# A change to a kernel

A Trainium2 kernel in Tile for eight cores. Each change is traced through the code before it is run; then its result is given, and at the end why.

## The inputs

From the reference program:

~~~python
D_MODEL = 1024
BATCH = 1
SEQ = 256
DEPTH = 2
CHUNK = 64
Q_BLOCK = 128
EPS = 1e-6
A_HEADS = 4
A_DK = 64
A_DV = 2 * A_DK
B_HEADS = 4
B_DH = 64
IDX_HEADS = 8
IDX_DIM = 32
DSA_TOPK_MAX = 256
C_HEADS = 4
C_Q_LORA = 256
C_KV_LORA = 128
C_NOPE = 32
C_ROPE = 16
C_DV = 64
ROPE_THETA = 10000.0
REL_BUCKETS = 32
REL_MAX_DIST = 128
N_GROUPS = 4
EXPERTS_PER_GROUP = 8
N_EXPERTS = N_GROUPS * EXPERTS_PER_GROUP
TOP_K_IN_GROUP = 2
D_EXPERT = 512
MOE_BLOCK = 256
IN_SPLITS = (A_HEADS * 2 * A_DK, A_HEADS * 2 * A_DK, A_HEADS * A_DV,
             B_HEADS * B_DH, B_HEADS * B_DH, B_HEADS * B_DH,
             IDX_HEADS * IDX_DIM, IDX_DIM, IDX_HEADS,
             C_Q_LORA, C_KV_LORA, C_ROPE)
D_IN = sum(IN_SPLITS)
D_MIX = A_HEADS * A_DV + B_HEADS * B_DH + C_HEADS * C_DV
kernel_name = "hymba_style_diff_dsa_mla_hiermoe"
_drawn_inputs = setup_float32
def setup_float32(seed: int = 0) -> dict:
    key = jax.random.key(0)
    ks = jax.random.split(key, 24)
    f32 = jnp.float32
    def nrm(k, shape, scale):
        return jax.random.normal(k, shape, f32) * scale
    def gain(k, shape):
        return 1.0 + 0.02 * jax.random.normal(k, shape, f32)
    return {
        "x": nrm(ks[0], (BATCH, SEQ, D_MODEL), 1.0),
        "w_in": nrm(ks[1], (DEPTH, D_MODEL, D_IN), D_MODEL ** -0.5),
        "w_out": nrm(ks[2], (DEPTH, D_MIX, D_MODEL), D_MIX ** -0.5),
        "norm_mix": gain(ks[3], (DEPTH, D_MODEL)),
        "norm_ffn": gain(ks[4], (DEPTH, D_MODEL)),
        "rel_bias": nrm(ks[5], (REL_BUCKETS, A_HEADS + B_HEADS), 0.5),
        "lam_q1": nrm(ks[6], (DEPTH, A_DK), 0.1),
        "lam_k1": nrm(ks[7], (DEPTH, A_DK), 0.1),
        "lam_q2": nrm(ks[8], (DEPTH, A_DK), 0.1),
        "lam_k2": nrm(ks[9], (DEPTH, A_DK), 0.1),
        "diff_subln": gain(ks[10], (DEPTH, A_DV)),
        "mla_q_norm": gain(ks[11], (DEPTH, C_Q_LORA)),
        "mla_kv_norm": gain(ks[12], (DEPTH, C_KV_LORA)),
        "w_uq": nrm(ks[13], (DEPTH, C_Q_LORA, C_HEADS * (C_NOPE + C_ROPE)), C_Q_LORA ** -0.5),
        "w_ukv": nrm(ks[14], (DEPTH, C_KV_LORA, C_HEADS * (C_NOPE + C_DV)), C_KV_LORA ** -0.5),
        "w_group": nrm(ks[15], (DEPTH, D_MODEL, N_GROUPS), D_MODEL ** -0.5),
        "b_group": nrm(ks[16], (DEPTH, N_GROUPS), 0.01),
        "w_expert": nrm(ks[17], (DEPTH, D_MODEL, N_EXPERTS), D_MODEL ** -0.5),
        "b_expert": nrm(ks[18], (DEPTH, N_EXPERTS), 0.01),
        "w_gate": nrm(ks[19], (DEPTH, N_EXPERTS, D_MODEL, D_EXPERT), D_MODEL ** -0.5),
        "w_up": nrm(ks[20], (DEPTH, N_EXPERTS, D_MODEL, D_EXPERT), D_MODEL ** -0.5),
        "w_down": nrm(ks[21], (DEPTH, N_EXPERTS, D_EXPERT, D_MODEL), D_EXPERT ** -0.5),
        "norm_final": gain(ks[22], (D_MODEL,)),
    }
def setup_float32(seed=0):
    import zlib
    import numpy as np
    out = dict(_drawn_inputs(seed))
    spreads = {}
    factors = {'mla_q_norm': 4.51,
     'mla_kv_norm': 3.78,
     'b_group': 4.081,
     'b_expert': 3.679,
     'norm_final': 8.009,
     'lam_q2': 4.663}
    for name, (base, spread) in spreads.items():
        noise = np.random.default_rng([zlib.crc32(name.encode()), seed]).standard_normal(out[name].shape)
        drawn = base * np.exp(spread * noise) if base else spread * noise
        out[name] = __import__('jax').numpy.asarray(drawn.astype(out[name].dtype))
    for name, factor in factors.items():
        out[name] = (out[name] * factor).astype(out[name].dtype)
    return out
def setup_inputs():
    return {k: jnp.asarray(v).astype(jnp.bfloat16) for k, v in setup_float32(0).items()}
~~~

## The kernel

This version passes the check below. Parts that the changes do not touch are left out, as marked.

~~~python
import math
import numpy as np
import ml_dtypes
from concourse import mybir
import concourse.bass as bass
import concourse.tile as tile
BF = mybir.dt.bfloat16
F32 = mybir.dt.float32
HF = mybir.dt.float16
I32 = mybir.dt.int32
Op = mybir.AluOpType
AF = mybir.ActivationFunctionType
AX = mybir.AxisListType
GROUPS = [list(range(8))]
NEG = -1.0e30
EPS = 1e-6
RING = 14
def input_shard_spec():
    ax = ("core_a", "core_b", "hbm")
    return {
        "w_gate": (None, ax, None, None),
        "w_up": (None, ax, None, None),
        "w_down": (None, ax, None, None),
    }
def _bucket(rel):
    half, exact = 16, 8
    ret = np.where(rel > 0, half, 0)
    n = np.abs(rel)
    nf = np.maximum(n, 1).astype(np.float32)
    large = exact + (
        np.log(nf / np.float32(exact)).astype(np.float32) / np.float32(math.log(128 / exact)) * np.float32(half - exact)
    ).astype(np.int32)
    large = np.minimum(large, half - 1)
    return ret + np.where(n < exact, n, large)
# ... lines 35 to 67 left out
def kernel(tc, ins, outs):
# ... lines 69 to 73 left out
    pid = nc.sync.partition_id()
    half, hd = pid % 2, pid // 2
# ... lines 76 to 78 left out
    with contextlib.ExitStack() as st:
        cst = st.enter_context(tc.sbuf_pool(name="cst", bufs=1))
        wp = st.enter_context(tc.sbuf_pool(name="wp", bufs=1))
        ring = st.enter_context(tc.sbuf_pool(name="ring", bufs=RING))
        wk = st.enter_context(tc.sbuf_pool(name="wk", bufs=1))
        w2 = st.enter_context(tc.sbuf_pool(name="w2", bufs=1))
        psp = st.enter_context(tc.psum_pool(name="psp", bufs=8))
        dr = st.enter_context(tc.tile_pool(name="dr", bufs=1, space=bass.MemoryType.DRAM))
        def bank(shape=(128, 512), dt=F32):
            return psp.tile(list(shape), dt, name="bank", tag="bank")
        def warm(n, behind=None):
            w = bank()
            if behind is not None:
                nc.tensor.matmul(w[0:32, 0:32], lhsT=onesf[0:32, 0:32], rhs=behind, start=True, stop=True)
            for _ in range(n):
                nc.tensor.matmul(w[:, :], lhsT=cb[:, 0:128], rhs=cb[:, 0:512], start=True, stop=True)
        dep = mybir.DependencyInfo(mybir.DependencyClass.Sync, mybir.DependencyReason.DATA)
        chain = []
        last = {}
        holds = []
        def after(inst, prev):
            if prev is not None:
                tc.add_manual_dep(inst.ins, prev.ins.name, dep, reason="pool order")
            return inst
        def chained(out, in_, us=1.6):
            d = nc.sync.dma_start(out=out, in_=in_)
            fly = 0.0
            for i in range(len(chain) - 1, -1, -1):
                fly += chain[i][1]
                if fly >= 4.4:
                    tc.add_manual_dep(d.ins, chain[i][0].ins.name, dep, reason="pace")
                    break
            for h in holds:
                tc.add_manual_dep(d.ins, h[0].ins.name, dep, reason="behind the exchange")
                h[1] -= us
            while holds and holds[0][1] <= 0:
                holds.pop(0)
            chain.append((d, us))
        def hold(inst):
            holds.append([inst, 4.5])
        ET = mybir.EngineType
        st.enter_context(tc.manual_schedule(engines={ET.PE, ET.Activation, ET.DVE}))
        def plain(o, i, us=0.0):
            return nc.sync.dma_start(out=o, in_=i)
        x = ins["x"]
        xt = wk.tile([128, 2, 1024], BF, name="xt", tag="bigx")
        for j in range(2):
            plain(xt[:, j, :], x[0][128 * j : 128 * j + 128, :])
        cf = cst.tile([128, packed.shape[1]], F32, name="cf")
        nc.scalar.dma_start(out=cf[:], in_=dconst[:, :])
        cb = cf[:].bitcast(BF)
        C = {k: cb[:, o : o + n] for k, (o, n) in coff.items()}
        ident = C["ident"]
        ropek = cf[:, packed.shape[1] - 64 :].rearrange("p (j f) -> p j f", j=2)
        gbf = cst.tile([128, 5, 8], BF, name="gbf")
        nc.scalar.dma_start(out=gbf[:, 0:2, :], in_=ins["norm_mix"][:, :].rearrange("l (p k) -> p l k", k=8))
        gst = cst.tile([8, 128], BF, name="gst")
# ... lines 136 to 139 left out
        mhalf = cst.tile([128, 4], F32, name="mhalf")
        nc.gpsimd.memset(mhalf[:], -0.5)
        wexpt = cst.tile([128, 1], F32, name="wexpt")
        nc.scalar.activation(wexpt[:], mhalf[:, 0:1], AF.Exp)
        wz, wqk, wob, wuq, wukv, wr_b = {}, {}, {}, {}, {}, {}
        def attn_loads(l):
            wv = ins["w_in"][l].rearrange("(p k) f -> p k f", k=8)
            wz[l] = wp.tile([128, 8, 888], BF, name="wz", tag="wz")
            wqk[l] = wp.tile([128, 8, 384], BF, name="wqk", tag="wqk")
            wuq[l] = wp.tile([128, 2, 48], BF, name="wuq", tag="wuq")
            wukv[l] = wp.tile([128, 96], BF, name="wukv", tag="wukv")
            return [
                (wz[l][:, :, 0:296], wv[:, :, 2304:2600], 1.84),
                (wz[l][:, :, 296:696], wv[:, :, 2600:3000], 2.48),
                (wz[l][:, :, 696:824], wv[:, :, bass.ds(hd * 128 + 1024, 128)], 1.46),
                (wqk[l][:, :, 128:256], wv[:, :, bass.ds(hd * 128 + 512, 128)], 1.46),
                (wqk[l][:, :, 0:128], wv[:, :, bass.ds(hd * 128, 128)], 1.46),
                (wuq[l][:], ins["w_uq"][l].rearrange("(k p) f -> p k f", p=128)[:, :, bass.ds(hd * 48, 48)], 0.14),
                (wukv[l][:], ins["w_ukv"][l][:, bass.ds(hd * 96, 96)], 0.14),
                (wqk[l][:, :, 320:384], wv[:, :, bass.ds(hd * 64 + 1792, 64)], 0.73),
                (wqk[l][:, :, 256:320], wv[:, :, bass.ds(hd * 64 + 1536, 64)], 0.73),
                (wz[l][:, :, 824:888], wv[:, :, bass.ds(hd * 64 + 2048, 64)], 0.73),
            ]
        def load_out_weights(l):
            wob[l] = wp.tile([128, 2, 1024], BF, name="wob", tag="wob")
            chained(wob[l][:, 0, :], ins["w_out"][l][bass.ds(hd * 128, 128), :], 0.8)
            chained(wob[l][0:64, 1, :], ins["w_out"][l][bass.ds(hd * 64 + 512, 64), :], 0.4)
            chained(wob[l][64:128, 1, :], ins["w_out"][l][bass.ds(hd * 64 + 768, 64), :], 0.4)
            wr_b[l] = (wp.tile([128, 32], BF, name="wrg", tag="wrg"), wp.tile([128, 256], BF, name="wre", tag="wre"))
            chained(wr_b[l][0][:], ins["w_group"][l].rearrange("(p k) f -> p (k f)", k=8), 0.1)
            chained(wr_b[l][1][:], ins["w_expert"][l].rearrange("(p k) f -> p (k f)", k=8), 0.1)
        tab = cst.tile([32, 2], BF, name="tab")
        hc = cst.tile([128, 160], F32, name="hc")
        hot = cst.tile([32, 256], F32, name="hot")
        def load_tables():
            with nc.allow_non_contiguous_dma("tiny table columns"):
                plain(tab[:].unsqueeze(2), ins["rel_bias"][:, :].rearrange("b (g h) -> b g h", g=2)[:, :, bass.ds(hd, 1)])
            plain(hot[:], dhot[bass.ds(half, 1), :, :].rearrange("o p f -> (o p) f"))
            plain(hc[:], dhalf[bass.ds(half, 1), :, :].rearrange("o p f -> (o p) f"))
        loads0 = attn_loads(0)
        chained(*loads0[0])
        load_tables()
        for ld_ in loads0[1:]:
            chained(*ld_)
        maskt = hc[:, 0:128].bitcast(BF)
        oht = hot[:].bitcast(BF)
        ropeq = hc[:, 128:160]
        lamt = wk.tile([2, 4, 64], BF, name="lamt", tag="hh")
        rbias = cst.tile([32, 2, 40], BF, name="rbias")
        wik4, wkr, wuqg, wukvg = {}, {}, {}, {}
        identh = cst.tile([128, 128], HF, name="identh")
        gTm = cst.tile([128, 16], F32, name="gTm")
        g_mix = [gTm[:, 8 * l : 8 * l + 8] for l in range(2)]
        hT = wk.tile([128, 256, 8], HF, name="hT", tag="hT")
        junk = wk.tile([128, 2, 1024], BF, name="junk", tag="ypart")
        gT = cst.tile([128, 32], F32, name="gT")
        nc.vector.tensor_copy(gTm[:].rearrange("p (a k) -> p a k", k=8), gbf[:, 0:2, :])
        warm(5)
        ssx = [wk.tile([128, 1], F32, name=f"ssx{j}") for j in range(2)]
        rx = [wk.tile([128, 1], F32, name=f"rx{j}") for j in range(2)]
        rx2 = [wk.tile([128, 1], F32, name=f"rx2{j}") for j in range(2)]
        dgx = [wk.tile([128, 128], HF, name=f"dgx{j}") for j in range(2)]
# ... lines 202 to 208 left out
        wik4[0] = wk.tile([128, 8, 4, 32], BF, name="wik4", tag="xsel")
        nc.scalar.copy(wik4[0][:], wz[0][:, :, 256:288].unsqueeze(2).to_broadcast([128, 8, 4, 32]))
        nc.vector.tensor_scalar(dgx[0][:], identh[:], rx2[0][:], 0.0, Op.mult, Op.add)
        tpx = {}
        def xtrans(j, q4):
            tp = tpx[j, q4] = bank((128, 4, 128))
            for k in range(4):
                nc.tensor.matmul(tp[:, k, :], lhsT=xt[:, j, 4 * q4 + k :: 8], rhs=dgx[j][:], start=True, stop=True)
        def xevac(j, q4):
            nd = 4 if q4 == 0 else 2
            ks = slice(4 * q4, 4 * q4 + nd)
            nc.vector.tensor_tensor(
                hT[:, 128 * j : 128 * j + 128, ks].rearrange("p t k -> p k t"),
                tpx[j, q4][:, 0:nd, :],
                g_mix[0][:, ks].unsqueeze(2).to_broadcast([128, nd, 128]),
                Op.mult,
            )
            for k in range(nd, 4):
                kk = 4 * q4 + k
                nc.scalar.activation(hT[:, 128 * j : 128 * j + 128, kk], tpx[j, q4][:, k, :], AF.Identity, scale=g_mix[0][:, kk : kk + 1])
# ... lines 229 to 233 left out
        for i, n in enumerate(("lam_q1", "lam_k1", "lam_q2", "lam_k2")):
            after(nc.gpsimd.dma_start(out=lamt[:, i, :], in_=ins[n][:, :]), rxi)
        bp = bank((2, 512))
        nc.tensor.matmul(bp[:, :], lhsT=tab[:], rhs=oht, start=True, stop=True)
        bvt = cst.tile([2, 512], BF, name="bvt")
        nc.scalar.copy(bvt[:], bp[:, :])
        scr = dr.tile([2, 512], BF, name="scr")
        scri = after(nc.gpsimd.dma_start(out=scr[:, :], in_=bvt[:]), rxi)
# ... lines 242 to 249 left out
        iota1f = cst.tile([128, 32], F32, name="iota1f")
        onesf = cst.tile([128, 128], F32, name="onesf")
        iota32 = cst.tile([32, 32], F32, name="iota32")
        identf = cst.tile([128, 128], F32, name="identf")
        nc.gpsimd.memset(onesf[:], 1.0)
        oneh = cst.tile([128, 1], HF, name="oneh")
        nc.gpsimd.memset(oneh[:], 1.0)
        epst = cst.tile([128, 1], F32, name="epst")
        nc.gpsimd.memset(epst[:], EPS)
        lam_init = [0.8 - 0.6 * math.exp(-0.3 * l) for l in range(2)]
        nlam = cst.tile([128, 2], F32, name="nlam")
        lamb = cst.tile([128, 2], F32, name="lamb")
        for l in range(2):
            nc.gpsimd.memset(lamb[:, l : l + 1], -lam_init[l])
        g_sub = cst.tile([128, 2], F32, name="g_sub")
        rbf = cst.tile([32, 2, 40], F32, name="rbf")
        qsc = 48.0 ** -0.5
        xT = wk.tile([128, 8, 32], F32, name="xT0")
# ... lines 268 to 271 left out
        def late_loads(behind):
            for sl, n in ((slice(0, 4), "b_group"), (slice(8, 40), "b_expert")):
                after(nc.gpsimd.dma_start(out=rbias[:, :, sl], in_=ins[n][:, :].partition_broadcast(32)), behind)
        def later_constants():
            after(nc.gpsimd.tensor_copy(iota1f[:], C["iota1"]), last["rope"])
            after(nc.gpsimd.tensor_scalar(iota32[:], C["iota1"][0:32, :], -1.0, 0.0, Op.add, Op.add), last["rope"])
            after(nc.gpsimd.tensor_copy(identf[:], ident), last["rope"])
            for l in range(2):
                after(nc.gpsimd.tensor_scalar(g_sub[:, l : l + 1], gT[:, 24 + l : 25 + l], 1.0 - lam_init[l], 0.0, Op.mult, Op.add), last["rope"])
        lam_t = {}
        def lambdas0():
            lp = wk.tile([2, 2, 64], F32, name="lp", tag="xgf")
            ls = cst.tile([2, 2], F32, name="ls")
            for i in range(2):
                nc.vector.scalar_tensor_tensor(lp[:, i, :], lamt[:, 2 * i, :], 1.0, lamt[:, 2 * i + 1, :], Op.mult, Op.mult, accum_out=ls[:, i : i + 1])
            le = cst.tile([2, 2], F32, name="le")
            nc.scalar.activation(le[:], ls[:], AF.Exp)
            lam_t["le"] = le
        def lambdas1():
            le = lam_t["le"]
            ld = cst.tile([2, 2], F32, name="ld")
            nc.vector.scalar_tensor_tensor(ld[:], C["ident"][0:2, 0:2], le[:, 1:2], C["ident"][0:2, 0:2], Op.mult, Op.mult)
            ld2 = cst.tile([2, 2], F32, name="ld2")
            nc.vector.scalar_tensor_tensor(ld2[:], C["ident"][0:2, 0:2], le[:, 0:1], ld[:], Op.mult, Op.subtract)
            lam_t["ld2"] = ld2
        def lambdas2():
            pla = bank((128, 2))
            nc.tensor.matmul(pla[:, :], lhsT=onesf[0:2, :], rhs=lam_t["ld2"][:], start=True, stop=True)
            for l in range(2):
                nc.scalar.activation(nlam[:, l : l + 1], pla[:, l : l + 1], AF.Identity, scale=-1.0, bias=lamb[:, l : l + 1])
        def residual():
            nc.gpsimd.memset(rbias[:, :, 4:8], -3.0e38)
            after(nc.gpsimd.tensor_copy(rbf[:], rbias[:]), last["an"])
            tpo = bank((128, 8, 32), BF)
            for k in range(8):
                nc.tensor.transpose(tpo[:, k, :], xo[:, k::8], ident[0:32, 0:32])
            nc.scalar.copy(xT[:], tpo[:])
        xo = wk.tile([32, 1024], BF, name="xo", tag="xrow")
        plain(xo[:], x[0][bass.ds(pid * 32, 32), :])
        biasT = cst.tile([128, 2, 256], BF, name="biasT")
        biasA = cst.tile([128, 256], BF, name="biasA")
        wexp = {}
        pieces = ([], [])
        def load_expert(l, kind, e):
            t = ring.tile([128, 4096], BF, name="we", tag="we")
# ... lines 317 to 326 left out
            else:
                src = ins[kind][l, e].rearrange("(p k) f -> p (k f)", k=8)
                w = 2048 // n
                for i in range(2 * n):
                    pieces[0].append((t[:, w * i : w * i + w], src[:, w * i : w * i + w], 1.6 / n))
        def expert_loads(l, which):
            pieces[0].clear()
            pieces[1].clear()
            for k, e in which:
                load_expert(l, k, e)
            return pieces[0] + pieces[1]
        order = [(k, e) for k in ("w_gate", "w_up") for e in range(4)]
        down = [("w_down", e) for e in range(4)]
        def load_bias(prev):
            for i in range(2):
                v = scr[i, 16:272]
                v = bass.AP(v.tensor, v.offset, [[32, 8], [1, 16], [1, 256]])
                after(nc.gpsimd.dma_start(out=biasT[:, i, :], in_=v), prev)
        for p in expert_loads(0, order[:2]):
            chained(*p)
        load_out_weights(0)
        for p in expert_loads(0, order[2:]) + expert_loads(0, down):
            chained(*p)
        def softmax_rows(ps, pname):
            nm = w2.tile([128, 1], F32, name=pname + "nm")
            nc.vector.tensor_reduce(nm[:], ps, AX.X, Op.max, negate=True)
            pe = w2.tile([128, 256], HF, name=pname + "pe")
            sm = w2.tile([128, 1], F32, name=pname + "sm")
            nc.scalar.activation(pe[:], ps, AF.Exp, bias=nm[:], accum_out=sm[:])
            rs = w2.tile([128, 1], F32, name=pname + "rs")
            nc.vector.reciprocal(rs[:], sm[:])
            return pe, rs
        def transpose_p(src, name):
            tps = bank((128, 2, 128), HF)
            for j in range(2):
                nc.tensor.transpose(tps[:, j, :], src[:, 128 * j : 128 * j + 128], identh[:])
            o = w2.tile([128, 2, 128], HF, name=name)
            return tps, o
        def prep_index(l):
            wik4[l] = wk.tile([128, 8, 4, 32], BF, name="wik4", tag="xsel")
            nc.scalar.copy(wik4[l][:], wz[l][:, :, 256:288].unsqueeze(2).to_broadcast([128, 8, 4, 32]))
        def prep_rope(l, prev=None):
            wkr[l] = wk.tile([128, 8, 32], BF, name="wkr", tag="wkr")
            after(nc.gpsimd.tensor_copy(wkr[l][:, :, 0:16], wz[l][:, :, 680:696]), prev)
            after(nc.gpsimd.tensor_copy(wkr[l][:, :, 16:24], wz[l][:, :, 688:696]), prev)
            return after(nc.gpsimd.tensor_copy(wkr[l][:, :, 24:32], wz[l][:, :, 680:688]), prev)
        def prep_latent(l, prev=None):
            wuqg[l] = wk.tile([128, 2, 64], HF, name="wuqg", tag="wuqg")
            for f in range(2):
                after(nc.gpsimd.tensor_scalar(wuqg[l][:, f, 0:48], wuq[l][:, f, :], g_q[l][:, f : f + 1], qsc, Op.mult, Op.mult), prev)
            after(nc.gpsimd.tensor_copy(wuqg[l][:, :, 48:56], wuqg[l][:, :, 40:48]), prev)
            nc.gpsimd.tensor_copy(wuqg[l][:, :, 56:64], wuqg[l][:, :, 32:40])
            wukvg[l] = wk.tile([128, 96], HF, name="wukvg", tag="wukvg")
            last[l] = after(nc.gpsimd.tensor_scalar(wukvg[l][:], wukv[l][:], g_kv[l], 0.0, Op.mult, Op.add), prev)
        def attention(l, hT):
            hk = [hT[:, :, k] for k in range(8)]
            hq = wk.tile([128, 8, 8, 16], HF, name="hq", tag="th")
# ... lines 384 to 391 left out
            ikT = wk.tile([128, 256], HF, name="ikT", tag="ikT")
# ... lines 393 to 396 left out
            iw = wk.tile([128, 8], F32, name="iw", tag="iw")
# ... lines 398 to 402 left out
            iqT = wk.tile([128, 2, 128], HF, name="iqT", tag="iqT")
            nc.vector.tensor_copy(iqT[:], ps_iq[:])
            dg = wk.tile([128, 4, 128], HF, name="dg", tag="ysl")
# ... lines 406 to 415 left out
            rl = wk.tile([128, 4, 2, 256], HF, name="rl", tag="yq")
# ... lines 417 to 428 left out
            cT = wk.tile([128, 4, 128], HF, name="cT", tag="cT")
            nc.scalar.copy(cT[:].rearrange("p a b -> p (a b)"), ps_c[:, :])
            csq = wk.tile([128, 4, 128], HF, name="csq", tag="hTm")
# ... lines 432 to 446 left out
            ps_k = bank((128, 256))
            for k in range(8):
                nc.tensor.matmul(ps_k[:, :], lhsT=wqk[l][:, k, 128:256], rhs=hk[k], start=k == 0, stop=k == 7)
            kAT = wk.tile([128, 256], HF, name="kAT", tag="kAT")
            nc.scalar.copy(kAT[:], ps_k[:])
            sc = [wk.tile([128, 256], F32, name=f"sc{i}", tag=f"sc{i}") for i in range(2)]
            m8 = wk.tile([128, 8, 8], F32, name="m8", tag="m8")
            state = [psc[:, :], 0]
            def rounds(n):
                for _ in range(n):
                    cur, r = state
                    nc.vector.max(m8[:, r, :], cur)
                    nc.vector.match_replace(sc[r % 2][:], m8[:, r, :], cur, -3.0e38)
                    state[0], state[1] = sc[r % 2][:], r + 1
# ... lines 461 to 470 left out
            for j in range(2):
                for k in range(8):
                    nc.tensor.matmul(pkr[:, j, :], lhsT=hT[:, 128 * j : 128 * j + 128, k], rhs=wkr[l][:, k, :], start=k == 0, stop=k == 7)
            ce = wk.tile([128, 4], F32, name="ce", tag="ce")
            nc.scalar.activation(ce[:, 0:3], pc[:, 256:259], AF.Identity, bias=epst[:])
            cr = wk.tile([128, 4], F32, name="cr", tag="cr")
            last["cr"] = nc.gpsimd.tensor_tensor(cr[:, 0:3], ce[:, 0:3], mhalf[:, 0:3], Op.pow)
            rounds(3)
            ps_q = bank((128, 128))
            for k in range(8):
                nc.tensor.matmul(ps_q[:, :], lhsT=wqk[l][:, k, 0:128], rhs=hql[k], start=k == 0, stop=k == 7)
            qAT = wk.tile([128, 128], HF, name="qAT", tag="qAT")
            nc.scalar.activation(qAT[:], ps_q[:], AF.Identity, scale=0.125)
            vv = wk.tile([128, 2, 192], HF, name="vv", tag="vv")
            pvs = []
            def values(j):
                pv = bank((128, 192))
                for k in range(8):
                    nc.tensor.matmul(pv[:, :], lhsT=hT[:, 128 * j : 128 * j + 128, k], rhs=wz[l][:, k, 696:888], start=k == 0, stop=k == 7)
                pvs.append(pv)
            if l == 0:
                after(nc.gpsimd.tensor_tensor(biasA[:], biasT[:, 0, :], maskt, Op.add), last["cr"])
# ... lines 493 to 498 left out
            kq = wk.tile([128, 2, 48], HF, name="kq", tag="kq")
            rk = w2.tile([128, 2, 32], F32, name="rk")
            nc.vector.tensor_tensor(rk[:], pkr[:], ropek, Op.mult)
            nc.gpsimd.tensor_tensor(kq[:, :, 32:48], rk[:, :, 0:16], rk[:, :, 16:32], Op.add)
            qq = wk.tile([128, 48], HF, name="qq", tag="qq")
            vC = wk.tile([128, 2, 64], HF, name="vC", tag="vC")
            rq = w2.tile([128, 32], F32, name="rq")
# ... lines 506 to 510 left out
            nmA = [w2.tile([128, 1], F32, name=f"nmA{m}") for m in range(2)]
            peA = [w2.tile([128, 256], HF, name=f"peA{m}") for m in range(2)]
            smA = w2.tile([128, 2], F32, name="smA")
# ... lines 514 to 520 left out
            qkT = wk.tile([48, 3, 128], HF, name="qkT", tag="qkT")
# ... lines 522 to 527 left out
            rsA = w2.tile([128, 2], F32, name="rsA")
            nc.vector.reciprocal(rsA[:], smA[:])
            c1 = w2.tile([128, 1], F32, name="c1")
            nc.vector.tensor_tensor(c1[:], rsA[:, 1:2], nlam[:, l : l + 1], Op.mult)
            t1 = w2.tile([128, 256], HF, name="t1")
# ... lines 533 to 540 left out
            nc.tensor.matmul(plc[:, :], lhsT=qkT[:, 0, :], rhs=qkT[:, 1:3, :].rearrange("p a b -> p (a b)"), start=False, stop=True)
            ps_bk = bank((64, 256))
            for k in range(8):
                nc.tensor.matmul(ps_bk[:, :], lhsT=wqk[l][:, k, 320:384], rhs=hk[k], start=k == 0, stop=k == 7)
            ps_bq = bank((64, 128))
            for k in range(8):
                nc.tensor.matmul(ps_bq[:, :], lhsT=wqk[l][:, k, 256:320], rhs=hql[k], start=k == 0, stop=k == 7)
            nmC = w2.tile([128, 1], F32, name="nmC")
            nc.vector.tensor_reduce(nmC[:], plc[:, :], AX.X, Op.max, negate=True)
            peC = w2.tile([128, 256], HF, name="peC")
            smC = w2.tile([128, 1], F32, name="smC")
            nc.scalar.activation(peC[:], plc[:, :], AF.Exp, bias=nmC[:], accum_out=smC[:])
            aw = wk.tile([128, 256], HF, name="aw", tag="aw")
            nc.vector.scalar_tensor_tensor(aw[:], peA[0][:], rsA[:, 0:1], t1[:], Op.mult, Op.add)
            rounds(1)
            rsC = w2.tile([128, 1], F32, name="rsC")
            nc.vector.reciprocal(rsC[:], smC[:])
            pCn = wk.tile([128, 256], HF, name="pCn", tag="pCn")
# ... lines 559 to 561 left out
            kBT = wk.tile([64, 256], HF, name="kBT", tag="kBT")
            nc.scalar.copy(kBT[:], ps_bk[:])
            qBT = wk.tile([64, 128], HF, name="qBT", tag="qBT")
# ... lines 565 to 568 left out
            an = w2.tile([128, 1], F32, name="an")
            jk3 = w2.tile([128, 128], HF, name="jk2")
            nc.scalar.activation(jk3[:], po[:], AF.Square, scale=128.0 ** -0.5, accum_out=an[:])
            an2 = w2.tile([128, 1], F32, name="an2")
            nc.gpsimd.tensor_scalar(an2[:], an[:], EPS, 0.0, Op.add, Op.add)
            an3 = w2.tile([128, 1], F32, name="an3")
# ... lines 575 to 585 left out
            oA = wk.tile([128, 128], HF, name="oA", tag="oA")
            nc.scalar.activation(oA[:], po[:], AF.Identity, scale=an3[:])
            mixA = wk.tile([128, 128], HF, name="mixA", tag="mixA")
# ... lines 589 to 591 left out
            mixB = wk.tile([128, 128], HF, name="mixB", tag="mixB")
# ... lines 593 to 597 left out
            selb = wk.tile([128, 256], BF, name="selb", tag="selb")
# ... lines 599 to 604 left out
            pBn = wk.tile([128, 256], HF, name="pBn", tag="pBn")
            nc.vector.tensor_scalar(pBn[:], pB[:], rB[:], 0.0, Op.mult, Op.add)
            bTT = w2.tile([128, 2, 128], HF, name="pBT")
# ... lines 608 to 615 left out
            yp = wk.tile([128, 1024], HF, name="yp", tag="t2")
# ... lines 617 to 623 left out
            yr = wk.tile([128, 1024], HF, name="yr", tag="yr")
            with tc.collective(replica_groups=GROUPS, shared_outs=[yr[:]], sems=1, stream="y") as cc:
                (rv,) = cc.sems
                inc = cc.remote_dma_broadcast_einops(yr[:], yp[:], remote_sem=rv, rearrange="R (S t) f -> S (R t) f")
                cc.wait_inc(rv, inc, acquire=[yr[:]])
            return yr
        def moe(l, yr, xT):
            wrf = wk.tile([128, 8, 40], F32, name="wrf", tag="wrf")
# ... lines 632 to 639 left out
            x2 = wk.tile([128, 8, 32], F32, name=f"x2_{l}")
            nc.vector.tensor_tensor(x2[:], px[:], xT[:], Op.add)
            sq = wk.tile([128, 8, 32], BF, name="sq", tag="sq")
            nc.scalar.activation(sq[:], x2[:], AF.Square)
            xgb = wk.tile([128, 8, 32], HF, name="xgb", tag="xgb")
# ... lines 645 to 648 left out
            G = wk.tile([32, 33], F32, name="G", tag="G")
            ms = w2.tile([32, 1], F32, name="ms")
# ... lines 651 to 659 left out
            xrow = wk.tile([32, 1024], HF, name="xrow", tag="xrow")
            nc.scalar.copy(xrow[:, 0:512], prow[0][:, :])
            nc.scalar.copy(xrow[:, 512:1024], prow[1][:, :])
            lg = wk.tile([32, 48], F32, name="lg", tag="lg")
            nc.vector.scalar_tensor_tensor(lg[:, 0:40], pr2[:, 0:40], G[:, 32:33], rbf[:, l, :], Op.mult, Op.add)
            xa = wk.tile([128, 2, 1024], HF, name="xa", tag="hT" if l else "bigx")
            with tc.collective(replica_groups=GROUPS, shared_outs=[xa[:]], sems=1, stream="x") as cc:
                (rv,) = cc.sems
                inc = cc.remote_dma_broadcast_einops(xa[:], xrow[:], remote_sem=rv, repeat="R (h t) f -> S (R t) h f", sizes={"h": 2})
                cc.wait_inc(rv, inc, acquire=[xa[:]])
            gl8 = lg[:, 0:8]
            gm = wk.tile([32, 8], F32, name="gm", tag="gm")
            gi = wk.tile([32, 8], mybir.dt.uint32, name="gi", tag="gi")
            nc.vector.max(gm[:], gl8)
            nc.vector.max_index(gi[:], gm[:], gl8)
            gne = wk.tile([32, 4], F32, name="gne", tag="gne")
            nc.vector.tensor_tensor(gne[:], gi[:, 0:1].to_broadcast([32, 4]), iota32[:, 0:4], Op.not_equal)
            ngm = wk.tile([32, 1], F32, name="ngm", tag="ngm")
            nc.vector.tensor_scalar(ngm[:], gm[:, 0:1], -1.0, 0.0, Op.mult, Op.add)
            ge = wk.tile([32, 4], F32, name="ge", tag="ge")
            gs = wk.tile([32, 1], F32, name="gs", tag="gs")
            nc.scalar.activation(ge[:], lg[:, 0:4], AF.Exp, bias=ngm[:], accum_out=gs[:])
            el = wk.tile([32, 4, 8], F32, name="el", tag="el")
            nc.vector.scalar_tensor_tensor(el[:], gne[:].unsqueeze(2).to_broadcast([32, 4, 8]), -1.0e30, lg[:, 8:40].rearrange("p (g e) -> p g e", g=4), Op.mult, Op.add)
            em = wk.tile([32, 8], F32, name="em", tag="em")
            ei = wk.tile([32, 8], mybir.dt.uint32, name="ei", tag="ei")
            elf = el[:].rearrange("p g e -> p (g e)")
            nc.vector.max(em[:], elf)
            e2 = wk.tile([32, 1], F32, name="e2", tag="e2")
            nc.scalar.activation(e2[:], em[:, 0:1], AF.Exp, bias=em[:, 1:2], scale=-1.0)
            nc.vector.max_index(ei[:], em[:], elf)
            o1 = wk.tile([32, 32], F32, name="o1", tag="o1")
            nc.vector.tensor_tensor(o1[:], ei[:, 0:1].to_broadcast([32, 32]), iota32[:], Op.is_equal)
            o2 = wk.tile([32, 32], F32, name="o2", tag="o2")
            nc.vector.tensor_tensor(o2[:], ei[:, 1:2].to_broadcast([32, 32]), iota32[:], Op.is_equal)
            dn = wk.tile([32, 1], F32, name="dn", tag="dn")
            nc.vector.scalar_tensor_tensor(dn[:], e2[:], 1.0, gs[:], Op.add, Op.mult)
            o3 = wk.tile([32, 32], F32, name="o3", tag="o3")
            nc.vector.scalar_tensor_tensor(o3[:], o2[:], e2[:], o1[:], Op.mult, Op.add)
            g1 = wk.tile([32, 1], F32, name="g1", tag="g1")
            nc.vector.reciprocal(g1[:], dn[:])
            last["g"] = nc.vector.tensor_scalar(G[:, 0:32], o3[:], g1[:], 0.0, Op.mult, Op.add)
            GA = wk.tile([128, 2, 33], F32, name="GA", tag="GA")
            with tc.collective(replica_groups=GROUPS, shared_outs=[GA[:]], sems=1, stream="g") as cc:
                (rv,) = cc.sems
                inc = cc.remote_dma_broadcast_einops(GA[:], G[:], remote_sem=rv, repeat="R (h t) f -> S (R t) h f", sizes={"h": 2})
                cc.wait_inc(rv, inc, acquire=[GA[:]])
            if l == 1:
                feed(last["g"], len(rest))
            mk = wk.tile([128, 2, 4], BF, name="mk", tag="mk")
            nc.vector.tensor_scalar(mk[:], GA[:, :, bass.ds(vpid * 4, 4)], 0.0, 0.0, Op.is_gt, Op.add)
            gmy = wk.tile([128, 2, 4], F32, name="gmy", tag="gmy")
            nc.vector.tensor_copy(gmy[:], GA[:, :, bass.ds(vpid * 4, 4)])
            rhl = wk.tile([128, 2, 2], BF, name="rhl", tag="rhl")
# ... lines 714 to 722 left out
            rm = wk.tile([128, 8], F32, name="rm", tag="rm")
            nc.vector.scalar_tensor_tensor(rm[:], prk[:, 0:8], 1.0, mk[:].rearrange("p j e -> p (j e)"), Op.add, Op.mult)
            cmax = wk.tile([128, 1], I32, name="cmax", tag="cmax")
            nc.vector.tensor_reduce(cmax[:], prk[:, 8:12], AX.X, Op.max)
            ypart = wk.tile([128, 2, 1024], BF, name="ypart", tag="ypart")
            def moe_round(first):
                D = wk.tile([128, 8, 32], BF, name="D", tag="D")
                nc.vector.tensor_tensor(D[:], iota1f[:].unsqueeze(1).to_broadcast([128, 8, 32]), rm[:].unsqueeze(2).to_broadcast([128, 8, 32]), Op.is_equal)
                Dv = D[:].rearrange("p (j e) s -> p j (e s)", j=2)
                DG = wk.tile([128, 8, 32], BF, name="DG", tag="DG")
# ... lines 733 to 738 left out
                xsel = wk.tile([128, 8, 128], HF, name="xsel", tag="xsel")
# ... lines 740 to 745 left out
                rs = wk.tile([128, 1], F32, name="rslot", tag="rslot")
                nc.vector.tensor_reduce(rs[:], prs[:, :], AX.X, Op.add)
                rsh = wk.tile([128, 1], F32, name="rsh", tag="rsh")
                nc.vector.tensor_scalar(rsh[:], rs[:], 0.5, 0.0, Op.mult, Op.add)
                rs2 = wk.tile([128, 1], F32, name="rs2", tag="rs2")
# ... lines 751 to 754 left out
                DT = wk.tile([128, 2, 128], BF, name="DT", tag="DT")
# ... lines 756 to 761 left out
                th = wk.tile([128, 512], F32, name="th", tag="th")
                nc.scalar.activation(th[:], pg[:, :], AF.Tanh, scale=rsh[:])
                t2 = wk.tile([128, 512], F32, name="t2", tag="t2")
                nc.vector.scalar_tensor_tensor(t2[:], th[:], 1.0, pg[:, :], Op.add, Op.mult)
                hh = wk.tile([128, 512], BF, name="hh", tag="hh")
                thp = [bank((128, 2, 128), BF) for _ in range(2)]
                hTm = wk.tile([128, 4, 128], BF, name="hTm", tag="hTm")
# ... lines 769 to 774 left out
                ysl = wk.tile([128, 1024], BF, name="ysl", tag="ysl")
# ... lines 776 to 806 left out
            yq = wk.tile([128, 2, 1024], BF, name="yq", tag="yq")
            with tc.collective(replica_groups=GROUPS, shared_outs=[yq[:]], sems=1, stream="q") as cc:
                (rv,) = cc.sems
                inc = cc.remote_dma_broadcast_einops(yq[:], ypart[:], remote_sem=rv, rearrange="R (S t) j f -> S (R t) j f")
                cc.wait_inc(rv, inc, acquire=[yq[:]])
            px = bank((128, 8, 32))
            for k in range(8):
                for j in range(2):
                    nc.tensor.matmul(px[:, k, 16 * j : 16 * j + 16], lhsT=yq[:, j, k::8], rhs=C["selm"], start=True, stop=True)
            x3 = wk.tile([128, 8, 32], F32, name=f"x3_{l}")
            nc.vector.tensor_tensor(x3[:], px[:], x2[:], Op.add)
            return x3
        def rstd_rows(xv, paired=False):
            sq = wk.tile([128, 8, 32], BF, name="sq3", tag="sq")
            if paired:
                nc.scalar.activation(sq[:].rearrange("p k (h t) -> p k h t", h=2), xv, AF.Square)
            else:
                nc.scalar.activation(sq[:], xv[:], AF.Square)
            pr = bank((32, 4))
            for k in range(8):
                nc.tensor.matmul(pr[:, 0:1], lhsT=sq[:, k, :], rhs=C["ones"][:, 0:1], start=k == 0, stop=k == 7)
            ms = w2.tile([32, 1], F32, name="ms")
            nc.vector.tensor_scalar(ms[:], pr[:, 0:1], 1.0 / 1024.0, EPS, Op.mult, Op.add)
            r = w2.tile([32, 1], F32, name="rr")
            ri = nc.gpsimd.tensor_tensor(r[:], ms[:], mhalf[0:32, 0:1], Op.pow)
            return r, ri
        yr = attention(0, hT)
        loads1 = attn_loads(1)
        for ld_ in loads1[:3]:
            chained(*ld_)
        x3 = moe(0, yr, xT)
        prep_index(1)
        xg = wk.tile([128, 8, 32], F32, name="xgf", tag="xgf")
        nc.vector.tensor_tensor(xg[:], x3[:], g_mix[1].unsqueeze(2).to_broadcast([128, 8, 32]), Op.mult)
        r, ri = rstd_rows(x3)
        hold(last["q"])
        for ld_ in loads1[3:]:
            chained(*ld_)
        prep_rope(1, ri)
        prep_latent(1, ri)
        dgr = wk.tile([32, 32], F32, name="dgr")
# ... lines 848 to 850 left out
        ho = wk.tile([128, 32, 8], HF, name="ho")
        hoi = nc.vector.tensor_tensor(ho[:].rearrange("p t k -> p k t"), xg[:], pbr[:, :].unsqueeze(1).to_broadcast([128, 8, 32]), Op.mult)
        hold(hoi)
        load_out_weights(1)
        for p in expert_loads(1, order[:7]):
            chained(*p)
        hT1 = wk.tile([128, 256, 8], HF, name="hT1", tag="hT")
        hT1f = hT1[:].rearrange("p (r t) k -> p r (t k)", t=32)
        with tc.collective(replica_groups=GROUPS, shared_outs=[hT1f], sems=1, stream="h") as cc:
            (rv,) = cc.sems
            inc = cc.remote_dma_broadcast_einops(hT1f, ho[:].rearrange("p t k -> p (t k)"), remote_sem=rv, repeat="R p f -> S p R f")
            cc.wait_inc(rv, inc, acquire=[hT1f])
        warm(9)
        rest = []
        def feed(mark, n):
            if not rest:
                rest.extend(expert_loads(1, order[7:]) + expert_loads(1, down))
            hold(mark)
            for p in rest[:n]:
                chained(*p)
            del rest[:n]
        yr = attention(1, hT1)
        x5 = moe(1, yr, x3)
        xg = wk.tile([128, 8, 32], HF, name="xgo", tag="xgf")
# ... lines 875 to 881 left out
        orow = [wk.tile([32, 512], BF, name=f"orow{f}") for f in range(2)]
        oa = [pl_.tile([128, 2, 512], BF, name=f"oa{f}", tag=tg) for f, (pl_, tg) in enumerate(((wk, "bigx"), (wp, "wqk")))]
# ... lines 884 to 887 left out
        for f in (1, 0):
            with tc.collective(replica_groups=GROUPS, shared_outs=[oa[f][:]], sems=1, stream=f"o{f}") as cc:
                (rv,) = cc.sems
                inc = cc.remote_dma_broadcast_einops(oa[f][:], orow[f][:], remote_sem=rv, repeat="R (h t) f -> S (R t) h f", sizes={"h": 2})
                cc.wait_inc(rv, inc, acquire=[oa[f][:]])
            (nc.scalar if f else nc.sync).dma_start(out=ov[:, :, 512 * f : 512 * f + 512], in_=oa[f][:])
~~~

## The check

Each version is built for the chip and then run in the instruction-level simulator with its race detector on. The run must end, and the outputs must be finite and agree with the reference within bounds. A version can fail by a data race, a semaphore race, a deadlock, NaN or inf, wrong values, a read of memory that it has not written, or a refusal by the build. The simulator fills memory that was never written with NaN and refuses most reads of bytes that still belong to an earlier tile. Tile gives a tile its slot at its first write; tiles of one tag take their slots in the order in which the code first writes them, while other ready work may be reordered; a deadlock over slots is found when the kernel is built.

## Change 1, to the kernel above

~~~diff
--- before.py
+++ after.py
@@ -14,7 +14,7 @@
 GROUPS = [list(range(8))]
 NEG = -1.0e30
 EPS = 1e-6
-RING = 14
+RING = 12
 def input_shard_spec():
     ax = ("core_a", "core_b", "hbm")
     return {
@@ -141,24 +141,39 @@
         nc.gpsimd.memset(mhalf[:], -0.5)
         wexpt = cst.tile([128, 1], F32, name="wexpt")
         nc.scalar.activation(wexpt[:], mhalf[:, 0:1], AF.Exp)
-        wz, wqk, wob, wuq, wukv, wr_b = {}, {}, {}, {}, {}, {}
+        wz, wh, wob, wuq, wukv, wr_b = {}, {}, {}, {}, {}, {}
+        wsrc, wpk = {}, {}
+        SEG = ((512, 128), (0, 128), (1792, 64), (1536, 64), (1024, 128), (2048, 64))
+        POS = (0, 128, 256, 320, 384, 512)
+        def row_load(l):
+            wsrc[l] = wp.tile([128, 2304], BF, name="wsrc", tag="wsrc")
+            wv = ins["w_in"][l].rearrange("(p k) f -> p k f", k=8)[:, bass.ds(pid, 1), 0:2304]
+            return (wsrc[l][:].unsqueeze(1), wv, 1.82)
+        def pack(l, i, eng):
+            if l not in wpk:
+                wpk[l] = wp.tile([128, 8, 576], BF, name="wpk", tag="wpk")
+            c0, n = SEG[i]
+            o = wpk[l][:].rearrange("p (h b) c -> p h b c", b=2)[:, :, :, POS[i] : POS[i] + n]
+            v = wsrc[l][:, c0 : c0 + 4 * n].rearrange("p (h c) -> p h c", h=4).unsqueeze(2).to_broadcast([128, 4, 2, n])
+            return (eng.copy if eng is nc.scalar else eng.tensor_copy)(o, v)
+        def exchange(l, prev=None):
+            wh[l] = wp.tile([128, 8, 576], BF, name="wh", tag="wh")
+            with tc.collective(replica_groups=GROUPS, shared_outs=[wh[l][:]], sems=1, stream=f"w{l}") as cc:
+                (rv,) = cc.sems
+                inc = cc.remote_dma_broadcast_einops(wh[l][:], wpk[l][:], remote_sem=rv, rearrange="R P S F -> S P R F")
+                last["ex"] = cc.last_trigger
+                after(cc.last_trigger, prev)
+                cc.wait_inc(rv, inc, acquire=[wh[l][:]])
         def attn_loads(l):
             wv = ins["w_in"][l].rearrange("(p k) f -> p k f", k=8)
-            wz[l] = wp.tile([128, 8, 888], BF, name="wz", tag="wz")
-            wqk[l] = wp.tile([128, 8, 384], BF, name="wqk", tag="wqk")
+            wz[l] = wp.tile([128, 8, 696], BF, name="wz", tag="wz")
             wuq[l] = wp.tile([128, 2, 48], BF, name="wuq", tag="wuq")
             wukv[l] = wp.tile([128, 96], BF, name="wukv", tag="wukv")
             return [
                 (wz[l][:, :, 0:296], wv[:, :, 2304:2600], 1.84),
                 (wz[l][:, :, 296:696], wv[:, :, 2600:3000], 2.48),
-                (wz[l][:, :, 696:824], wv[:, :, bass.ds(hd * 128 + 1024, 128)], 1.46),
-                (wqk[l][:, :, 128:256], wv[:, :, bass.ds(hd * 128 + 512, 128)], 1.46),
-                (wqk[l][:, :, 0:128], wv[:, :, bass.ds(hd * 128, 128)], 1.46),
                 (wuq[l][:], ins["w_uq"][l].rearrange("(k p) f -> p k f", p=128)[:, :, bass.ds(hd * 48, 48)], 0.14),
                 (wukv[l][:], ins["w_ukv"][l][:, bass.ds(hd * 96, 96)], 0.14),
-                (wqk[l][:, :, 320:384], wv[:, :, bass.ds(hd * 64 + 1792, 64)], 0.73),
-                (wqk[l][:, :, 256:320], wv[:, :, bass.ds(hd * 64 + 1536, 64)], 0.73),
-                (wz[l][:, :, 824:888], wv[:, :, bass.ds(hd * 64 + 2048, 64)], 0.73),
             ]
         def load_out_weights(l):
             wob[l] = wp.tile([128, 2, 1024], BF, name="wob", tag="wob")
@@ -177,6 +192,7 @@
             plain(hot[:], dhot[bass.ds(half, 1), :, :].rearrange("o p f -> (o p) f"))
             plain(hc[:], dhalf[bass.ds(half, 1), :, :].rearrange("o p f -> (o p) f"))
         loads0 = attn_loads(0)
+        chained(*row_load(0))
         chained(*loads0[0])
         load_tables()
         for ld_ in loads0[1:]:
@@ -209,6 +225,12 @@
         wik4[0] = wk.tile([128, 8, 4, 32], BF, name="wik4", tag="xsel")
         nc.scalar.copy(wik4[0][:], wz[0][:, :, 256:288].unsqueeze(2).to_broadcast([128, 8, 4, 32]))
         nc.vector.tensor_scalar(dgx[0][:], identh[:], rx2[0][:], 0.0, Op.mult, Op.add)
+        pack(0, 0, nc.scalar)
+        pack(0, 2, nc.scalar)
+        pack(0, 1, nc.vector)
+        after(pack(0, 4, nc.gpsimd), rxi)
+        pki = after(pack(0, 5, nc.gpsimd), rxi)
+        hold(pki)
         tpx = {}
         def xtrans(j, q4):
             tp = tpx[j, q4] = bank((128, 4, 128))
@@ -231,14 +253,16 @@
         xevac(0, 0)
         nc.vector.tensor_scalar(dgx[1][:], identh[:], rx2[1][:], 0.0, Op.mult, Op.add)
         xevac(0, 1)
+        pack(0, 3, nc.vector)
+        exchange(0, pki)
         for i, n in enumerate(("lam_q1", "lam_k1", "lam_q2", "lam_k2")):
-            after(nc.gpsimd.dma_start(out=lamt[:, i, :], in_=ins[n][:, :]), rxi)
+            plain(lamt[:, i, :], ins[n][:, :])
         bp = bank((2, 512))
         nc.tensor.matmul(bp[:, :], lhsT=tab[:], rhs=oht, start=True, stop=True)
         bvt = cst.tile([2, 512], BF, name="bvt")
         nc.scalar.copy(bvt[:], bp[:, :])
         scr = dr.tile([2, 512], BF, name="scr")
-        scri = after(nc.gpsimd.dma_start(out=scr[:, :], in_=bvt[:]), rxi)
+        nc.scalar.dma_start(out=scr[:, :], in_=bvt[:])
         xtrans(1, 0)
         xtrans(1, 1)
         xevac(1, 0)
@@ -345,7 +369,10 @@
         for p in expert_loads(0, order[:2]):
             chained(*p)
         load_out_weights(0)
-        for p in expert_loads(0, order[2:]) + expert_loads(0, down):
+        for p in expert_loads(0, order[2:4]):
+            chained(*p)
+        chained(*row_load(1))
+        for p in expert_loads(0, order[4:]) + expert_loads(0, down):
             chained(*p)
         def softmax_rows(ps, pname):
             nm = w2.tile([128, 1], F32, name=pname + "nm")
@@ -444,11 +471,6 @@
                     nc.tensor.matmul(psc[:, :], lhsT=lt, rhs=rl[:, h, tt, :], start=False, stop=n == 8)
             if l == 0:
                 lambdas2()
-            ps_k = bank((128, 256))
-            for k in range(8):
-                nc.tensor.matmul(ps_k[:, :], lhsT=wqk[l][:, k, 128:256], rhs=hk[k], start=k == 0, stop=k == 7)
-            kAT = wk.tile([128, 256], HF, name="kAT", tag="kAT")
-            nc.scalar.copy(kAT[:], ps_k[:])
             sc = [wk.tile([128, 256], F32, name=f"sc{i}", tag=f"sc{i}") for i in range(2)]
             m8 = wk.tile([128, 8, 8], F32, name="m8", tag="m8")
             state = [psc[:, :], 0]
@@ -471,6 +493,11 @@
             for j in range(2):
                 for k in range(8):
                     nc.tensor.matmul(pkr[:, j, :], lhsT=hT[:, 128 * j : 128 * j + 128, k], rhs=wkr[l][:, k, :], start=k == 0, stop=k == 7)
+            ps_k = bank((128, 256))
+            for k in range(8):
+                nc.tensor.matmul(ps_k[:, :], lhsT=wh[l][:, k, 0:128], rhs=hk[k], start=k == 0, stop=k == 7)
+            kAT = wk.tile([128, 256], HF, name="kAT", tag="kAT")
+            nc.scalar.copy(kAT[:], ps_k[:])
             ce = wk.tile([128, 4], F32, name="ce", tag="ce")
             nc.scalar.activation(ce[:, 0:3], pc[:, 256:259], AF.Identity, bias=epst[:])
             cr = wk.tile([128, 4], F32, name="cr", tag="cr")
@@ -478,7 +505,7 @@
             rounds(3)
             ps_q = bank((128, 128))
             for k in range(8):
-                nc.tensor.matmul(ps_q[:, :], lhsT=wqk[l][:, k, 0:128], rhs=hql[k], start=k == 0, stop=k == 7)
+                nc.tensor.matmul(ps_q[:, :], lhsT=wh[l][:, k, 128:256], rhs=hql[k], start=k == 0, stop=k == 7)
             qAT = wk.tile([128, 128], HF, name="qAT", tag="qAT")
             nc.scalar.activation(qAT[:], ps_q[:], AF.Identity, scale=0.125)
             vv = wk.tile([128, 2, 192], HF, name="vv", tag="vv")
@@ -486,7 +513,7 @@
             def values(j):
                 pv = bank((128, 192))
                 for k in range(8):
-                    nc.tensor.matmul(pv[:, :], lhsT=hT[:, 128 * j : 128 * j + 128, k], rhs=wz[l][:, k, 696:888], start=k == 0, stop=k == 7)
+                    nc.tensor.matmul(pv[:, :], lhsT=hT[:, 128 * j : 128 * j + 128, k], rhs=wh[l][:, k, 384:576], start=k == 0, stop=k == 7)
                 pvs.append(pv)
             if l == 0:
                 after(nc.gpsimd.tensor_tensor(biasA[:], biasT[:, 0, :], maskt, Op.add), last["cr"])
@@ -541,10 +568,10 @@
             nc.tensor.matmul(plc[:, :], lhsT=qkT[:, 0, :], rhs=qkT[:, 1:3, :].rearrange("p a b -> p (a b)"), start=False, stop=True)
             ps_bk = bank((64, 256))
             for k in range(8):
-                nc.tensor.matmul(ps_bk[:, :], lhsT=wqk[l][:, k, 320:384], rhs=hk[k], start=k == 0, stop=k == 7)
+                nc.tensor.matmul(ps_bk[:, :], lhsT=wh[l][:, k, 256:320], rhs=hk[k], start=k == 0, stop=k == 7)
             ps_bq = bank((64, 128))
             for k in range(8):
-                nc.tensor.matmul(ps_bq[:, :], lhsT=wqk[l][:, k, 256:320], rhs=hql[k], start=k == 0, stop=k == 7)
+                nc.tensor.matmul(ps_bq[:, :], lhsT=wh[l][:, k, 320:384], rhs=hql[k], start=k == 0, stop=k == 7)
             nmC = w2.tile([128, 1], F32, name="nmC")
             nc.vector.tensor_reduce(nmC[:], plc[:, :], AX.X, Op.max, negate=True)
             peC = w2.tile([128, 256], HF, name="peC")
@@ -706,6 +733,11 @@
                 cc.wait_inc(rv, inc, acquire=[GA[:]])
             if l == 1:
                 feed(last["g"], len(rest))
+            else:
+                for i in (0, 2, 4):
+                    pack(1, i, nc.scalar)
+                for i in (1, 3, 5):
+                    pack(1, i, nc.vector)
             mk = wk.tile([128, 2, 4], BF, name="mk", tag="mk")
             nc.vector.tensor_scalar(mk[:], GA[:, :, bass.ds(vpid * 4, 4)], 0.0, 0.0, Op.is_gt, Op.add)
             gmy = wk.tile([128, 2, 4], F32, name="gmy", tag="gmy")
@@ -760,7 +792,9 @@
                         for e in range(4):
                             nc.tensor.matmul(pp[32 * e : 32 * e + 32, :], lhsT=xsel[:, k, 32 * e : 32 * e + 32], rhs=wexp[(l, kind, e)][:, 512 * k : 512 * k + 512], start=k == 0, stop=k == 7, tile_position=(0, 32 * e))
                 th = wk.tile([128, 512], F32, name="th", tag="th")
-                nc.scalar.activation(th[:], pg[:, :], AF.Tanh, scale=rsh[:])
+                thi = nc.scalar.activation(th[:], pg[:, :], AF.Tanh, scale=rsh[:])
+                if first and l == 0:
+                    exchange(1, thi)
                 t2 = wk.tile([128, 512], F32, name="t2", tag="t2")
                 nc.vector.scalar_tensor_tensor(t2[:], th[:], 1.0, pg[:, :], Op.add, Op.mult)
                 hh = wk.tile([128, 512], BF, name="hh", tag="hh")
@@ -832,16 +866,19 @@
             return r, ri
         yr = attention(0, hT)
         loads1 = attn_loads(1)
-        for ld_ in loads1[:3]:
-            chained(*ld_)
         x3 = moe(0, yr, xT)
         prep_index(1)
         xg = wk.tile([128, 8, 32], F32, name="xgf", tag="xgf")
         nc.vector.tensor_tensor(xg[:], x3[:], g_mix[1].unsqueeze(2).to_broadcast([128, 8, 32]), Op.mult)
         r, ri = rstd_rows(x3)
+        hold(last["ex"])
+        chained(*loads1[0])
         hold(last["q"])
-        for ld_ in loads1[3:]:
+        for ld_ in loads1[1:]:
             chained(*ld_)
+        load_out_weights(1)
+        exl = expert_loads(1, order[:7])
+        chained(*exl[0])
         prep_rope(1, ri)
         prep_latent(1, ri)
         dgr = wk.tile([32, 32], F32, name="dgr")
@@ -851,8 +888,7 @@
         ho = wk.tile([128, 32, 8], HF, name="ho")
         hoi = nc.vector.tensor_tensor(ho[:].rearrange("p t k -> p k t"), xg[:], pbr[:, :].unsqueeze(1).to_broadcast([128, 8, 32]), Op.mult)
         hold(hoi)
-        load_out_weights(1)
-        for p in expert_loads(1, order[:7]):
+        for p in exl[1:]:
             chained(*p)
         hT1 = wk.tile([128, 256, 8], HF, name="hT1", tag="hT")
         hT1f = hT1[:].rearrange("p (r t) k -> p r (t k)", t=32)
@@ -880,7 +916,7 @@
             for f in range(2):
                 nc.tensor.matmul(pfs[f][:, k, :], lhsT=xg[:, k, :], rhs=identh[:, 64 * f : 64 * f + 64], start=True, stop=True)
         orow = [wk.tile([32, 512], BF, name=f"orow{f}") for f in range(2)]
-        oa = [pl_.tile([128, 2, 512], BF, name=f"oa{f}", tag=tg) for f, (pl_, tg) in enumerate(((wk, "bigx"), (wp, "wqk")))]
+        oa = [pl_.tile([128, 2, 512], BF, name=f"oa{f}", tag=tg) for f, (pl_, tg) in enumerate(((wk, "bigx"), (wp, "wh")))]
         ors = [orow[f][:].rearrange("t (p k) -> t k p", k=8) for f in range(2)]
         nc.vector.tensor_scalar(ors[0], pfs[0][:], r[:], 0.0, Op.mult, Op.add)
         nc.scalar.activation(ors[1], pfs[1][:], AF.Identity, scale=r[:])
~~~

### Trace

1. Hunks in order.
   - `RING` 14 to 12 (tag "we").
   - `wqk` goes and `wz` shrinks to 696 columns. New `wp` tags are "wsrc", "wpk" and "wh", with `row_load`, `pack` and `exchange` (streams w0, w1). `attn_loads` now returns four entries.
   - `row_load(0)` is chained first.
   - Five packs of layer 0 and `hold(pki)` are added.
   - The sixth pack and `exchange(0, pki)` are added. The `lamt` loads move to sync and the `scr` store to scalar.
   - `row_load(1)` goes between expert loads.
   - `ps_k` moves later, and the K, Q, V and B projections read `wh`.
   - Layer 1 packs follow the "g" collective; `exchange(1, thi)` follows the Tanh.
   - The loads of layer 1 around `moe(0, yr, xT)` are reordered; `load_out_weights(1)` and `exl` move up.
   - `oa[1]` takes tag "wh".

2. Space per partition. Removed: `wz` 8·192·2 = 3072, `wqk` 8·384·2 = 6144, two ring slots 2·8192 = 16384, in all 25600 bytes. Added: `wsrc` 4608, `wpk` 9216, `wh` 9216, in all 23040. The total falls by 2560 bytes.

3. Does the ring of 12 suffice? Layer 0 asks for 4 gate, 4 up and 4 down tiles, which is 12. Layer 1 asks for 7 through `order[:7]`, then 1 + 4 in `feed`, again 12. The layer 1 loads are written after `moe(0, ...)`, the layer 0 reader. Clearing `pieces` leaves `exl` intact, because `return pieces[0] + pieces[1]` builds a new list. The body of `load_expert` is partly left out.

4. Do the pack indices match the readers? Sources end at 512+512=1024, 0+512=512, 1792+256=2048, 1536+256=1792, 1024+512=1536 and 2048+256=2304, all within 2304. The six pieces together cover 0 to 2304. Head h goes to destinations 2h and 2h+1, and `hd = pid // 2` agrees for destinations 0, 3 (h=1) and 7 (h=3). The places 0, 128, 256, 320, 384, 512 meet the readers `0:128`, `128:256`, `256:320`, `320:384` and `384:576`. The columns fit.

5. Does `wh[:, k, :]` hold row k? Core R loads `bass.ds(pid, 1)` of the k axis, and `"R P S F -> S P R F"` puts sender R at index R. Index k therefore holds input row 8p+k, as the removed direct load did.

6. Are the new operands legal? The packs copy bf16 from SBUF to SBUF with partitions in dim 0 and three free dimensions. Pool touches no PSUM in them, in keeping with the Trainium skill's PSUM page, which denies GpSimd any PSUM access. Each copy keeps its dtype. The moved `lamt` and `scr` transfers neither cast nor transpose, and the Trainium skill's DMA page requires GpSimd only for cast or accumulate, so sync and scalar may issue them.

7. Can `scr` be read before its store lands? The store and the load are both accesses of the tile `scr`; the reader spans elements 16 to 510 of each row. `load_bias` builds its AP from `v.tensor`, so the handle is still that tile. The old order `after(..., rxi)` was on the store only and concerned the Pool queue. No printed line uses the dropped name `scri`; its possible users in left-out lines cannot be judged.

8. Is the layer 0 exchange fed? Packs 0, 2, 1, 4, 5, 3 all precede `exchange(0, pki)`, so all 576 columns of all 8 destinations are written. `chained(*row_load(0))` precedes every pack. `hold(pki)` delays later chained loads, while `pki` needs only `wsrc` and `rxi`, both from earlier loads. No cycle appears.

9. Is layer 1 of the exchange fed? `row_load(1)` reuses "wsrc" after the layer 0 packs read it. The packs of layer 1 come after the "g" collective, cover indices 0 to 5, and precede `exchange(1, thi)`. The second `wh` follows the readers in attention(0), and the peers' readiness belongs to `shared_outs`. The call site of `moe_round` is left out, so whether the first round stands outside a conditional is not visible.

10. Now the last reordering, line by line. `loads1 = attn_loads(1)` binds `wz[1] = wp.tile([128, 8, 696], ...)`: a fresh tile, and the returned list only describes transfers. Before the change, `for ld_ in loads1[:3]: chained(*ld_)` came next, and its first entry writes `wz[1][:, :, 0:296]`. That loop is removed. Then comes `x3 = moe(0, yr, xT)`, then the unchanged `prep_index(1)`.

11. What does `prep_index(1)` read? `nc.scalar.copy(wik4[l][:], wz[l][:, :, 256:288]...)` with l = 1, columns 256 to 287 for each of the 8 k. Who has written them by then? The entry covering them is `loads1[0]`, columns 0:296. Its only printed issue is `chained(*loads1[0])`, which stands after `prep_index(1)`, after `rstd_rows(x3)` and after `hold(last["ex"])`. `loads1[1]` covers 296:696 and is later still.

12. Could an earlier write be hidden? The left-out parts of `moe` lie between hunks that do not touch them. The earlier version issued `loads1[0]` through `loads1[:3]`, and a second issue inside `moe` would have been redundant. The layer 0 loads wrote the earlier tile under `wz[0]`, not `wz[1]`, although both share the one "wz" slot.

13. Could scheduling repair it? Dependencies follow the traced order: the copy is traced as a read with no earlier writer, and the later DMA becomes a writer that must come after that read. ACT is also under `manual_schedule`, so the copy stays where the code puts it. Nothing gives the copy a wait on the DMA. The bytes are therefore unwritten for this tile: old layer 0 contents of the slot, or no slot yet, since a slot comes with the first write.

14. The remaining readers of that hunk are in order: `prep_rope(1, ri)` and `prep_latent(1, ri)` follow `loads1[1:]`, which hold columns 680:696, `wuq` and `wukv`. `load_out_weights(1)` follows `moe(0, ...)`. `oa[1]` needs 2048 bytes of a 9216 byte slot, after the layer 1 readers. These close.

15. Weighing. The exchange itself holds up in its indices, space and feeding. The certain fault is the read of `wz[1][:, :, 256:288]` ahead of its only load; no timing changes it. It should be met as a read of a tile never written, or of bytes still belonging to the former tile. A build-time deadlock is the lesser alternative, because the slot would come only with a write that follows the read. Wrong values would arise only if the stale read were let through.

Verdict before the run: it reads memory that it has not written, or goes out of bounds (chance of passing: 4 in 100).

### Result

The version read memory that it had not written, or went out of bounds.

~~~text
concourse.bass_interp.WorkerFailure: Worker process crashed during simulation: 1 (exit code 1), 2 (exit code 1), 3 (exit code 1), 4 (exit code 1), 5 (exit code 1), 6 (exit code 1), 7 (exit code 1), 8 (exit code 1)
Worker 1 raised RuntimeError: Attempt to read data for sbuf tensor wz_709 (id: 132) accessed memory that's potentially conflicting with
- wz_140 (line 169, id: 15)
(The other workers' errors are in this exception's `raised`, and on stderr.)
~~~

## Trying a fix

Step 11 found it: wz_709 is `wz[1]`, whose columns 256:288 `prep_index(1)` copies before `chained(*loads1[0])`; wz_140 is the layer 0 tile still in the slot. The copy must follow that load, which keeps its new place behind the exchange.

~~~diff
--- before.py
+++ after.py
@@ -868,5 +868,4 @@
         loads1 = attn_loads(1)
         x3 = moe(0, yr, xT)
-        prep_index(1)
         xg = wk.tile([128, 8, 32], F32, name="xgf", tag="xgf")
         nc.vector.tensor_tensor(xg[:], x3[:], g_mix[1].unsqueeze(2).to_broadcast([128, 8, 32]), Op.mult)
@@ -874,4 +873,5 @@
         hold(last["ex"])
         chained(*loads1[0])
+        prep_index(1)
         hold(last["q"])
         for ld_ in loads1[1:]:
~~~

The load of columns 0:296 is now written before the copy, so the copy waits for it and `wz[1]` owns its slot. On ACT the copy stands after the Square in `rstd_rows`; the load waits only for the exchange trigger and earlier loads, none of which needs the copy. No tile is added. The first exchange has run, but its second use and the layer 1 projections may hide another fault behind this crash. Chance of passing: 80 in 100.

The patched version passed the check.

The pass confirms that the order of copy and load was the fault, and that nothing behind it fails the check; the patched version was not run on a chip. The patch cures it and keeps the exchange. The forecast's "waits only for the exchange trigger and earlier loads" is false: the load also waits for the layer 0 readers of the "wz" slot. Given up is the copy's place ahead of the Square: ACT now waits for the load after it. A place beside `prep_rope(1, ri)` would also follow the load.

## Why change 1 failed

The deciding rule, that the simulator refuses most reads of bytes still belonging to an earlier tile, comes from the stated check. A tile takes over its slot at its first write, and the copy was traced with no writer before it, so nothing made it wait for the load. Before the change the loop over `loads1[:3]` stood ahead of `moe(0, yr, xT)` and protected the copy.

A chip would be harmed (not run): by the code, the copy would fill `wik4[1]` with whatever the slot holds, likely layer 0's index-key weights, and layer 1 would select with those.

The trace in hindsight. Steps 10 to 13 decided it. The result confirms a refusal at the read, so the build deadlock weighed in step 15 did not occur.

The sums of step 2 (25600 removed, 23040 added) and the column ends of step 4 recount correctly. Step 3 rested partly on `load_expert`, step 7 on unseen users of `scri`, step 9 on the unseen call of `moe_round`. The patched version keeps the lines of those three and passed the check.

To carry over. When loads of a new tile are moved or dropped, confirm for each reader of that tile that writes covering all the bytes it reads stand earlier in the code. Creating the tile, or listing its loads, writes nothing.
